# A change to a kernel

A Trainium2 kernel in raw Bass. Each change is traced through the code before it is run; then its result is given, and at the end why.

## The inputs

From the reference program:

~~~python
D_MODEL = 1024
BATCH = 1
SEQ = 512
DEPTH = 1
MEM_LEN = 256
HEAD_DIM = 64
EPS = 1e-6
A_HEADS = 6
A_PATTERNS = ((128, 1), (512, 4), (2048, 16))
N_BUCKETS = 32
REL_MAX_DIST = 2048
B_HEADS = 4
B_KEY_DIM = 64
B_VAL_DIM = 96
B_CHUNK = 64
C_HEADS = 4
N_EXPERTS = 64
TOP_K = 8
N_GROUPS = 8
TOPK_GROUPS = 4
EXPERT_HIDDEN = 256
SHARED_HIDDEN = 256
ROUTED_SCALE = 2.5
MOE_BLOCK = 128
A_WIDTH = A_HEADS * HEAD_DIM
B_QK_WIDTH = B_HEADS * B_KEY_DIM
B_WIDTH = B_HEADS * B_VAL_DIM
C_WIDTH = C_HEADS * HEAD_DIM
N_BRANCHES = 3
IN_SPLITS = (A_WIDTH, A_WIDTH, A_WIDTH, B_QK_WIDTH, B_QK_WIDTH, B_WIDTH, B_WIDTH, C_WIDTH, N_BRANCHES * D_MODEL)
IN_WIDTH = sum(IN_SPLITS)
kernel_name = 'hybrid_dilated_hgrn2_memxattn_moe_block'
_drawn_inputs = setup_inputs
def setup_inputs(seed: int = 0) -> dict:
    key = jax.random.key(seed)
    ks = jax.random.split(key, 24)
    f32 = jnp.float32
    def nrm(k, shape, scale):
        return jax.random.normal(k, shape, f32) * scale
    def gain(k, shape):
        return 1.0 + 0.02 * jax.random.normal(k, shape, f32)
    L = DEPTH
    return {
        'x': nrm(ks[0], (BATCH, SEQ, D_MODEL), 1.0),
        'mem': nrm(ks[1], (BATCH, MEM_LEN, D_MODEL), 1.0),
        'attn_norm_g': gain(ks[2], (L, D_MODEL)),
        'w_in': nrm(ks[3], (L, D_MODEL, IN_WIDTH), D_MODEL ** -0.5),
        'q_norm_a': gain(ks[4], (L, HEAD_DIM)),
        'k_norm_a': gain(ks[5], (L, HEAD_DIM)),
        'rel_bias': nrm(ks[6], (N_BUCKETS, A_HEADS), 0.1),
        'lb_logits': nrm(ks[7], (DEPTH + 1, B_QK_WIDTH), 0.5),
        'out_norm_b': gain(ks[8], (L, B_WIDTH)),
        'mem_norm_g': gain(ks[9], (L, D_MODEL)),
        'w_mem_kv': nrm(ks[10], (L, D_MODEL, 2 * C_WIDTH), D_MODEL ** -0.5),
        'q_norm_c': gain(ks[11], (L, HEAD_DIM)),
        'k_norm_c': gain(ks[12], (L, HEAD_DIM)),
        'w_branch_a': nrm(ks[13], (L, A_WIDTH, D_MODEL), A_WIDTH ** -0.5),
        'w_branch_b': nrm(ks[14], (L, B_WIDTH, D_MODEL), B_WIDTH ** -0.5),
        'w_branch_c': nrm(ks[15], (L, C_WIDTH, D_MODEL), C_WIDTH ** -0.5),
        'w_out': nrm(ks[16], (L, D_MODEL, D_MODEL), D_MODEL ** -0.5),
        'ffn_norm_g': gain(ks[17], (L, D_MODEL)),
        'w_router': nrm(ks[18], (L, D_MODEL, N_EXPERTS), D_MODEL ** -0.5),
        'router_bias': nrm(ks[19], (L, N_EXPERTS), 0.01),
        'w_exp_up': nrm(ks[20], (L, N_EXPERTS, D_MODEL, 2 * EXPERT_HIDDEN), D_MODEL ** -0.5),
        'w_exp_down': nrm(ks[21], (L, N_EXPERTS, EXPERT_HIDDEN, D_MODEL), EXPERT_HIDDEN ** -0.5),
        'w_shared_up': nrm(ks[22], (L, D_MODEL, 2 * SHARED_HIDDEN), D_MODEL ** -0.5),
        'w_shared_down': nrm(ks[23], (L, SHARED_HIDDEN, D_MODEL), SHARED_HIDDEN ** -0.5),
    }
def setup_inputs(seed=0):
    import zlib
    import numpy as np
    out = dict(_drawn_inputs(seed))
    spreads = {}
    factors = {'q_norm_a': 3.409, 'mem_norm_g': 2.954, 'q_norm_c': 3.559}
    for name, (base, spread) in spreads.items():
        noise = np.random.default_rng([zlib.crc32(name.encode()), seed]).standard_normal(out[name].shape)
        drawn = base * np.exp(spread * noise) if base else spread * noise
        out[name] = __import__('jax').numpy.asarray(drawn.astype(out[name].dtype))
    for name, factor in factors.items():
        out[name] = (out[name] * factor).astype(out[name].dtype)
    return out
~~~

## The kernel

This version passes the check below. Parts that the changes do not touch are left out, as marked.

~~~python
from contextlib import ExitStack
import numpy as np
import concourse.bass as bass
from concourse import mybir
F32 = mybir.dt.float32
F32R = mybir.dt.float32r
I32 = mybir.dt.int32
U32 = mybir.dt.uint32
ALU = mybir.AluOpType
ACT = mybir.ActivationFunctionType
AX = mybir.AxisListType
P = 128
D, T, M = 1024, 512, 256
KD, NT, NM = D // P, T // P, M // P
HD = 64
AW, BK, BV, CW = 6 * HD, 4 * HD, 4 * 96, 4 * HD
VD = 96
EPS = 1e-6
LEVELS = 7
E, FH = 64, 256
# ... lines 21 to 23 left out
SPAN = T + P
QA, KA, VA, QB, IB, OG, QC, GATES = 0, 384, 768, 1152, 1664, 2048, 2432, 2688
A_PAIRS, C_PAIRS = 3, 2
# ... lines 27 to 38 stand in the diff
    level = np.where(c >= r, np.bitwise_xor(r, c), 1000)
    square = np.stack([r == c, r + c == P - 1, np.broadcast_to(c, (P, P)), r < c, np.ones((P, P)), level], 1)
    d = T - 1 - np.arange(SPAN)
    times = ((d >= 0) & (d <= 128)).astype(int) + ((d >= 0) & (d % 4 == 0)) + ((d >= 0) & (d % 16 == 0))
    far = 16 + (np.log(np.maximum(d, 1).astype(np.float32) / np.float32(16)) / np.float32(np.log(128.0))
                * np.float32(16)).astype(np.int32)
# ... lines 45 to 52 stand in the diff
    }
def ahead(n, last):
    return min(max(BLOCKS * (TURN - n) - LEAD, 0), BLOCKS) if last else BLOCKS
def view(a, *shape):
    names = "abcd"[:len(shape)]
    return a if len(shape) == 1 else a.rearrange(
        f"p ({' '.join(names)}) -> p {' '.join(names)}", **dict(zip(names[1:], shape[1:])))
def bcast(a, *shape):
    return a.broadcast_to(list(shape))
def build(nc, io, out, const, u_dram, table_dram, debug=None):
    ctx = ExitStack()
    with ctx:
        def sem(name):
# ... lines 66 to 70 left out
        def at(offset, *shape):
            return view(arena[:, offset:offset + int(np.prod(shape))], *shape)
        def take(*shape):
            offset = top[0]
            top[0] += int(np.prod(shape))
            assert top[0] <= words, top[0]
# ... lines 77 to 82 stand in the diff
        x_at = take(NT, D)
        x_tok = at(x_at, NT, D)
        hT_at = take(KD, T)
        bias_at = take(6, T)
        bias = at(bias_at, 6, T)
        ring_at = take(3, KD, T)
        gates_at = take(3 * KD, T)
# ... lines 90 to 94 left out
        ib_at, og_at = take(NT, BV), take(NT, BV)
        ib, og = at(ib_at, NT, BV), at(og_at, NT, BV)
        qc = at(take(NT, CW), NT, CW)
        staging_at = take(2, NT, P)
# ... lines 99 to 101 left out
        logits_at = take(2, T)
# ... lines 103 to 127 left out
        ro = [at(ib_at + n * 256, NT, E) for n in range(16)]
        (score, choice, masked, masked2, picked, weight, place) = ro[0:7]
        router_bias = at(ib_at + 11 * 256, E)
        rs = at(ib_at + 11 * 256 + E, 1024)
        def rounded(name, offset, *shape):
            n = int(np.prod(shape))
            tensor = nc.alloc_sbuf_tensor_at(name, [P, n], F32R, offset=arena_base + 4 * offset)
            return view(tensor[:, 0:n], *shape)
# ... lines 136 to 145 left out
        s_down_w = at(logits_at, 2, D)
        front_raw = [arena[:, ring_at + 2048 * n:ring_at + 2048 * (n + 1)] for n in range(2)]
# ... lines 148 to 168 stand in the diff
        eps = small[:, 298:299]
        ps = [ctx.enter_context(nc.psum_tensor(f"bank{n}", [P, 512], F32)) for n in range(8)]
        c_in = [sem(f"const_in{n}") for n in range(12)]
        x_in = [sem(f"x_in{t}") for t in range(NT)]
        mem_in = sem("mem_in")
        front_in = [sem(f"front_in{s}") for s in range(2)]
        front_high, front_low, front_used = map(sem, ("front_high", "front_low", "front_used"))
        f_done, f_high, f_low, gains_done, gains_out = map(sem, ("f_done", "f_high", "f_low", "gains_done", "gains_out"))
# ... lines 177 to 179 left out
        v_step = sem("v_step")
# ... lines 181 to 188 left out
        qk_done, max_ready, exp_done, pT_done, pT_out, pv_done, y_done = map(
            sem, ("qk_done", "max_ready", "exp_done", "pT_done", "pT_out", "pv_done", "y_done"))
        gate_done, gate_tanh, gate_out = map(sem, ("gate_done", "gate_tanh", "gate_out"))
        x_again, s_down_in = sem("x_again"), sem("s_down_in")
        yT_done, yT_high, yT_low, mix_done, mix_taken, mixed, mixT_high, mixT_low = map(
            sem, ("yT_done", "yT_high", "yT_low", "mix_done", "mix_taken", "mixed", "mixT_high", "mixT_low"))
        x1_done, x1_ready, x1_squared, x1_rooted, u_ready = map(sem, ("x1_done", "x1_ready", "x1_squared", "x1_rooted", "u_ready"))
        u_stored, uT_done, uT_high, uT_low, router_high, router_low = map(
            sem, ("u_stored", "uT_done", "uT_high", "uT_low", "router_high", "router_low"))
        r_done, r_tanh, r_turned, picked_ready, place_done, routed = map(sem, ("r_done", "r_tanh", "r_turned", "picked_ready", "place_done", "routed"))
        s_up, s_tanhed, s_hidden, s_hidT_done, s_hidT_out, s_down, out_ready, out_stored = map(
# ... lines 200 to 211 stand in the diff
        def block_shape(w):
            if w < G0:
# ... lines 214 to 228 left out
        for kind, k in plan:
            if kind == "group":
                units += [(groups[k][0], t) for t in range(tiles_of.get(groups[k][0], NT))]
            elif kind not in ("level", "increments"):
                units.append((kind, k))
        number = {u: n for n, u in enumerate(units)}
# ... lines 235 to 240 stand in the diff
            if w < G0:
                return (unit_done, group_done(w // 2)) if w % 2 else (front_used, w // 2 + 1)
# ... lines 243 to 249 left out
        def _(sp):
            for t in range(NT):
                sp.dma_start(x_tok[:, t, :], io["x"][0, t * P:(t + 1) * P, :]).then_inc(x_in[t], 16)
            for name, r0 in (("attn_norm_g", 0), ("mem_norm_g", 8), ("lb_logits", 20)):
                src = io[name].rearrange("a (k p) -> (a k) p", p=P)
# ... lines 255 to 286 left out
            for h in range(6):
                src = bass.AP(table_dram.tensor, h * SPAN, [[1, P], [1, T]])
# ... lines 289 to 292 left out
            with sp.Fori(0, (B0 - G0) // 2 - 1) as i:
                for q in range(2):
                    sp.wait_ge(front_low, i * 2 + (G0 + q + 1))
                    src = w_in[:, :, bass.ds(i * 512 + (GATES + 256 * (q + 2)), 256)]
                    sp.dma_start(raw_block(G0 + q), src).then_inc(front_in[q], 16)
# ... lines 298 to 300 left out
            sp.wait_ge(max_ready, A_PAIRS * UNITS)
            sp.dma_start(ffn_gain, bcast(io["ffn_norm_g"], P, D)).then_inc(c_in[11], 16)
# ... lines 303 to 309 stand in the diff
                sp.wait_ge(u_ready, t + 1)
                sp.dma_start(u_dram[t * P:(t + 1) * P, :], u_tok[:, t, :]).then_inc(u_stored, 16)
            sp.wait_ge(x1_done, 2 * NT)
# ... lines 313 to 351 left out
        def _(pool):
            pool.memset(eps, EPS).then_inc(c_in[8], 1)
            pool.wait_ge(c_in[8], 1)
            pool.memset(rel[32:33, :], 1.0).then_inc(c_in[8], 1)
            for n, name in enumerate(("q_norm_a", "k_norm_a", "q_norm_c", "k_norm_c")):
                for half in range(2):
                    pool.dma_start(gain_rows[16 + n:17 + n, half * HD:(half + 1) * HD], io[name]).then_inc(c_in[1], 16)
# ... lines 359 to 419 stand in the diff
                return nc.scalar.activation(o, i, ACT.Copy, **kw)
            def high_block(w):
                if w >= S0:
                    act.wait_ge(*((mixed, KD) if w == S0 else (x1_done, 2 * NT)))
# ... lines 424 to 433 left out
            nc.scalar.activation(small[:, 6:10], small[:, 0:4], ACT.Sqrt, bias=eps,
                                 scale=1.0 / D).then_inc(x_rooted, 1)
# ... lines 436 to 585 left out
            for t in range(NT):
# ... lines 587 to 590 left out
                nc.scalar.activation(small[:, 6 + t:7 + t], small[:, t:t + 1], ACT.Sqrt, bias=eps,
                                     scale=1.0 / D).then_inc(x1_rooted, 1)
# ... lines 593 to 599 left out
            nc.scalar.activation(r_sig[0:E, :], ps[4][0:E, :], ACT.Tanh, scale=0.5).then_inc(r_tanh, 1)
            for t in range(NT):
                act.wait_ge(s_up, t + 1)
                nc.scalar.activation(s_hid[:, t, :], ps[t][:, 0:FH], ACT.Tanh, scale=0.5).then_inc(s_tanhed, 1)
            def shared():
                for t in range(NT):
                    act.wait_ge(s_hidT_done, t + 1)
# ... lines 607 to 621 stand in the diff
                act.wait_ge(gT_done, m + 1)
                for half in range(2):
                    copy(gatheredT[:, n % 2, 0, 4 * half:4 * half + 4, :],
                         view(ps[half][:, 0:4 * ROWS], 4, ROWS)).then_inc(gT_high, 1)
            def gate_tanh_of(n, m, used):
                act.wait_ge(block_used, used)
                nc.scalar.activation(e_tanh[0:ROWS, n % 2, :], ps[2 + 3 * (n % 2)][0:ROWS, 0:FH], ACT.Tanh,
                                     scale=0.5).then_inc(tanh_done, 1)
# ... lines 630 to 635 left out
            def expert(n, m, u, round0, start=False, last=False):
                q, blocks = BLOCKS * n + LEAD, ahead(n, last)
                act.wait_ge(hidT_done, m + 1)
                copy(hidT[:, n % 2, 0, :], ps[3][:, 0:2 * ROWS]).then_inc(hidT_high, 1)
                if not start:
                    result(n + 1, m - 1, u + 2)
                for j in range(min(blocks, 2)):
                    high(q + j, u + (LEAD + j), round0)
                if not last or n + 1 < TURN:
                    gate_tanh_of(n + 1, m + 1, u + 4)
                if not last or n + 2 < TURN:
# ... lines 647 to 657 stand in the diff
                high(3, u0 + 3, rounds)
                gate_tanh_of(0, m0, u0 + 2)
                high_tokens(1, m0 + 1)
                high(4, u0 + 4, rounds)
                for n in range(TURN):
                    expert(n, m0 + n, u0 + BLOCKS * n, rounds, start=n == 0)
                with act.Fori(1, E // TURN - 1) as g:
                    for n in range(TURN):
                        expert(n, m0 + (g * TURN + n), u0 + (g * (BLOCKS * TURN) + BLOCKS * n), rounds + g * 2)
                last = E - TURN
                for n in range(TURN):
                    expert(n, m0 + (last + n), u0 + BLOCKS * (last + n), rounds + last // 2, last=True)
                result(TURN - 1, m0 + (E - 1), u0 + BLOCKS * E)
            expert_pass(0, 0, 0, shared)
            fullest = act.value_load(most_i[0:1, 0:1], min_val=0, max_val=T)
# ... lines 673 to 679 stand in the diff
            steps = [0]
            def then(ins):
                steps[0] += 1
                ins.then_inc(v_step, 1)
                dve.wait_ge(v_step, steps[0])
# ... lines 685 to 867 left out
                def then(ins):
                    k[0] += 1
                    ins.then_inc(v_step, 1)
                    dve.wait_ge(v_step, base + k[0])
# ... lines 872 to 965 left out
            def shared_hidden(t):
                dve.wait_ge(s_tanhed, t + 1)
                then(v.scalar_tensor_tensor(s_hid[:, t, :], s_hid[:, t, :], 1.0, ps[t][:, 0:FH], ALU.add, ALU.mult))
                v.scalar_tensor_tensor(s_hid[:, t, :], s_hid[:, t, :], 0.5, ps[t][:, FH:2 * FH], ALU.mult,
                                       ALU.mult).then_inc(s_hidden, 1)
            def shared():
                def take_down(t):
                    for half in range(2):
                        dve.wait_ge(s_down, 2 * t + half + 1)
                        x_v = x_tok[:, t, half * 512:(half + 1) * 512]
                        ins = v.tensor_tensor(x_v, x_v, ps[(2 * t + half) % 4][:, :], ALU.add)
                        if half:
# ... lines 978 to 991 stand in the diff
            best = view(rs[:, 0:256], NT * GROUPS, 8)
            for n in range(NT * GROUPS):
# ... lines 994 to 1026 left out
            v.tensor_scalar(picked, masked2, 2 * MASKED, None, ALU.is_lt).then_inc(picked_ready, 1)
            dve.wait_ge(picked_ready, 1)
            then(v.tensor_tensor(weight, score, picked, ALU.mult))
# ... lines 1030 to 1048 stand in the diff
                v.tensor_tensor(both[:, 1], raw[q % RAW], both[:, 0].bitcast(F32), ALU.subtract).then_inc(low_done, 1)
            def low_tokens(n, m):
                for half in range(2):
                    dve.wait_ge(gT_high, m * 2 + half + 1)
# ... lines 1053 to 1081 stand in the diff
                q, blocks = BLOCKS * n + LEAD, ahead(n, last)
                dve.wait_ge(hidT_high, m + 1)
                parts = hidT[:, n % 2, :, :]
# ... lines 1085 to 1124 stand in the diff
                    expert(n, m0 + n, n, u0 + BLOCKS * n)
                with dve.Fori(1, E // TURN - 1) as g:
                    for n in range(TURN):
                        expert(n, m0 + (g * TURN + n), g * TURN + n, u0 + (g * (BLOCKS * TURN) + BLOCKS * n))
# ... lines 1129 to 1142 stand in the diff
            tr = nc.tensor.transpose
            def products(bank, left, right, first, last):
                for q, (a, b) in enumerate(((0, 0), (1, 0), (0, 1))):
                    ins = mm(bank, left[a], right[b], start=first and q == 0, stop=last and q == 2)
                return ins
            def feature_major(f):
                if f >= 4:
                    pe.wait_ge(f_low, f - 3)
                src, tiles, k = (xn, NT, f) if f < KD else (mem, NM, f - KD)
# ... lines 1152 to 1154 left out
            def group(g, n):
                name, _, width = groups[g]
# ... lines 1157 to 1401 left out
            def shared():
                def turn_hidden(t):
                    pe.wait_ge(s_hidden, t + 1)
                    if t == 0:
                        pe.wait_ge(routed, 1)
                    elif t >= 2:
                        pe.wait_ge(s_hidT_out, t - 1)
                    for f in range(2):
                        last = tr(ps[6 - t % 2][:, f * P:(f + 1) * P], s_hid[:, t, f * P:(f + 1) * P], ident)
# ... lines 1411 to 1437 stand in the diff
                    last = tr(ps[k // 4][:, (k % 4) * ROWS:(k % 4 + 1) * ROWS], gathered[0:ROWS, n % 2, k * P:(k + 1) * P],
                              ident[0:ROWS, 0:ROWS])
                last.then_inc(gT_done, 1)
            def up(n, m, u):
                pe.wait_ge(gT_low, m * 2 + 2)
                for j in range(2):
                    pe.wait_ge(low_done, u + (j + 1))
                    both = split[(BLOCKS * n + j) % SPLIT]
                    for kk in range(4):
                        k = 4 * j + kk
# ... lines 1448 to 1460 stand in the diff
                    transpose_tokens(n + 2, m + 2, turn + (n + 2) // 2)
                pe.wait_ge(low_done, u + 3)
                pe.wait_ge(hidT_low, m + 1)
                if not isinstance(m, int) or m >= 1:
                    pe.wait_ge(y_ready, m)
                both = split[(BLOCKS * n + 2) % SPLIT]
                for half in range(2):
                    for f in range(2):
# ... lines 1469 to 1499 stand in the diff
def kernel(**inputs):
    import concourse.bacc as _bacc
    from concourse.bass_utils import run_bass_kernel_spmd as _run
    nc = _bacc.Bacc("TRN2", target_bir_lowering=False, num_devices=1)
    arrays, io, const = {}, {}, {}
    inputs["w_branches"] = np.concatenate([np.asarray(inputs[f"w_branch_{n}"])[0] for n in "abc"], 0)
    for name in _INS:
        a = np.ascontiguousarray(inputs[name])
        arrays[f"in_{name}_dram"] = a
        io[name] = nc.dram_tensor(f"in_{name}_dram", a.shape, mybir.dt.from_np(a.dtype), kind="ExternalInput").ap()
    for name, a in shape_constants().items():
        arrays[f"const_{name}_dram"] = a
        const[name] = nc.dram_tensor(f"const_{name}_dram", a.shape, mybir.dt.from_np(a.dtype), kind="ExternalInput").ap()
    out = nc.dram_tensor("out_0_dram", (1, T, D), F32, kind="ExternalOutput").ap()
    u_dram = nc.dram_tensor("u_rows", (T, D), F32).ap()
    table_dram = nc.dram_tensor("distance_table", (6, SPAN), F32).ap()
# ... lines 1516 to 1518 left out
~~~

## The check

Each version is built for the chip and then run in the instruction-level simulator with its race detector on. The run must end, and the outputs must be finite and agree with the reference within bounds. A version can fail by a data race, a semaphore race, a deadlock, NaN or inf, wrong values, a read of memory that it has not written, or a refusal by the build. The simulator fills memory that was never written with NaN and refuses most reads of bytes that still belong to an earlier tile.

## Change 1, to the kernel above

~~~diff
--- before.py
+++ after.py
@@ -27,12 +27,17 @@
 UNITS = 2 * NT
 EARLY = 3 * KD - (A_PAIRS + C_PAIRS) * UNITS // 2
 ROWS = 96
+DMA_ENGINES = 16
+SHARE = ROWS // DMA_ENGINES
 PASSES = -(-T // ROWS)
 TURN = 4
 BLOCKS = 3
 RAW, SPLIT = 6, 6
 LEAD = 5
 NO_TOKEN = 4096.0
+PER = P // DMA_ENGINES
+SETS = E // PER
+TO_INT = 12582912.0
 def shape_constants():
     i = np.arange(P)
     r, c = i[:, None], i[None, :]
@@ -45,8 +50,14 @@
     bucket = np.where(d < 16, d, np.minimum(far, 31))
     hot = (bucket[None, :] == np.arange(32)[:, None]) & (times > 0)[None, :]
     last = np.where(times > 0, np.log(np.maximum(times, 1)), MASKED)
-    tokens = np.stack([i + P * t - NO_TOKEN for t in range(NT)], 1)
+    tokens = np.stack([i + P * t - NO_TOKEN for t in range(NT) for _ in range(SETS)], 1)
+    engine, turn, share = np.arange(DMA_ENGINES), np.arange(TURN), np.arange(SHARE)
+    dealt_to = (engine[None, :] - turn[:, None] * (DMA_ENGINES // TURN)) % DMA_ENGINES
+    own = i[:, None] // DMA_ENGINES == np.arange(P // DMA_ENGINES)[None, :]
+    fold = np.arange(ROWS)[None, None, :] == (i[:, None] % DMA_ENGINES * SHARE + share[None, :])[:, :, None]
+    deal = np.concatenate([fold.reshape(P, SHARE * ROWS), np.broadcast_to(dealt_to.reshape(1, -1), (P, TURN * DMA_ENGINES)), own], 1)
     return {
+        "deal": np.ascontiguousarray(deal, dtype=np.float32),
         "square": np.ascontiguousarray(square, dtype=np.float32),
         "bucket": np.concatenate([hot, last[None, :]], 0).astype(np.float32),
         "tokens": np.ascontiguousarray(tokens, dtype=np.float32),
@@ -77,6 +88,8 @@
             return offset
         square = at(take(6, P), 6, P)
         ident, flip, counting, before, ones, level = (square[:, n, :] for n in range(6))
+        index = at(take(E), E).bitcast(U32)
+        slot_w = at(take(E), E)
         gains = at(take(32), 32)
         lb = at(take(8), 8)
         small = at(take(320), 320)
@@ -148,21 +161,29 @@
         front_split = [rounded(f"front_split{n}", ring_at + 4096 * (n + 1), 2, 2048) for n in range(2)]
         s_up_split = [rounded(f"s_up_split{n}", o, 2, 2048) for n, o in enumerate((gates_at + 8192, gates_at))]
         r_sig = at(ib_at + 2 * 256, T)
-        route_in = rounded("route_in", ib_at + 7 * 256, NT, E, 4)
+        w_high = rounded("w_high", ib_at + 7 * 256, NT, E)
+        w_low = ro[8]
+        p_hi, p_lo = ro[2], ro[3]
+        deal_in = at(bias_at + 2048, SHARE * ROWS + TURN * DMA_ENGINES + PER)
+        fold = rounded("fold", logits_at + 2048, SHARE, ROWS)
+        deal_more = at(logits_at + 2048 + SHARE * ROWS, TURN * DMA_ENGINES + PER)
+        dealt_to = view(deal_more[:, 0:TURN * DMA_ENGINES], TURN, DMA_ENGINES)
+        own = deal_more[:, TURN * DMA_ENGINES:TURN * DMA_ENGINES + PER]
+        lo_hot = rounded("lo_hot", gates_at + 4096, NT, E, DMA_ENGINES)
+        half_words = 2 * SETS * SHARE * 3 * PER
+        hi_hot = [rounded(f"hi_hot{h}", o, 2 * SETS, SHARE * 3, PER)
+                  for h, o in enumerate((bias_at, staging_at + 2 * D - half_words))]
+        own_part = rounded("own_part", ib_at, SHARE, 3, E)
         raw = [at(ring_at + 2048 * n, 4, 512) for n in (2, 3, 4, 5, 0, 1)]
         split = [rounded(f"split{n}", o, 2, 4, 512) for n, o in
                  enumerate((gates_at, gates_at + 4096, gates_at + 8192, hT_at, ka_at, x_at))]
         gathered = at(staging_at, 2, D)
         y_out = at(logits_at, 2, D)
-        select = rounded("select", logits_at + 2048, 2, NT, ROWS)
         gatheredT = rounded("gatheredT", bias_at, 2, 2, KD, ROWS)
-        hidT = rounded("hidT", logits_at + 2048 + 2 * NT * ROWS, 2, 2, 2 * ROWS)
+        hidT = rounded("hidT", logits_at + 2048 + 768, 2, 2, 2 * ROWS)
         hid = at(qa_at, 2, FH)
         e_tanh = at(qa_at + 512, 2, FH)
         e_act = at(qa_at + 1024, 2, FH)
-        index = small[:, 300:304].bitcast(U32)
-        add_index = small[:, 292:296].bitcast(U32)
-        slot_w = small[:, 304:308]
         most = small[:, 308:309]
         most_i = small[:, 309:310].bitcast(I32)
         rel = small[:, 312:318]
@@ -200,12 +221,13 @@
             sem, ("s_up", "s_tanhed", "s_hidden", "s_hidT_done", "s_hidT_out", "s_down", "out_ready", "out_stored"))
         raw_in = [sem(f"raw_in{s}") for s in range(RAW)]
         high_done, low_done, block_used = sem("high_done"), sem("low_done"), sem("block_used")
-        sel_ready, route_done, index_ready = map(sem, ("sel_ready", "route_done", "index_ready"))
+        place_split, hot_ready, set_done, own_ready, folded, index_ready = map(
+            sem, ("place_split", "hot_ready", "set_done", "own_ready", "folded", "index_ready"))
         gather_in = [sem(f"gather_in{n}") for n in range(2)]
         gT_done, gT_high, gT_low = map(sem, ("gT_done", "gT_high", "gT_low"))
         tanh_done, act_ready, hid_ready, hidT_done, hidT_high, hidT_low = map(
             sem, ("tanh_done", "act_ready", "hid_ready", "hidT_done", "hidT_high", "hidT_low"))
-        y_ready, added, cleared = map(sem, ("y_ready", "added", "cleared"))
+        y_ready, added = map(sem, ("y_ready", "added"))
         groups = [("qf", QB, 512), ("qa", QA, AW), ("ka", KA, AW), ("va", VA, AW), ("ib", IB, BV), ("og", OG, BV),
                   ("kv", None, 2 * CW), ("qc", QC, CW)]
         G0, B0, O0, S0 = 16, 28, 32, 36
@@ -235,6 +257,10 @@
         token_major = {"qa": (qa, AW), "ka": (ka, AW), "va": (va, AW), "ib": (ib, BV), "og": (og, BV), "qc": (qc, CW)}
         def group_done(g):
             return number[groups[g][0], tiles_of.get(groups[g][0], NT) - 1] + 1
+        def one(e):
+            return slice(e, e + 1) if isinstance(e, int) else bass.ds(e, 1)
+        def set_bank(g):
+            return ((ps[4], 144 * g), (ps[7], 144 * (g - 3)), (ps[6 - g % 2], 256))[min(g // 3, 2)]
         def score_at(c, h):
             return (c // 2 * 2 + h % 2) * 4 + c % 2 * 2 + h // 2
         def used(w):
@@ -303,7 +329,8 @@
             sp.dma_start(x_tok[:, :, :], io["x"][0].rearrange("(t p) d -> p t d", p=P)).then_inc(x_again, 16)
             sp.wait_ge(yT_done, KD)
             sp.dma_start(router_bias, bcast(io["router_bias"], P, E)).then_inc(c_in[9], 16)
-            sp.dma_start(rs[:, 616:620], const["tokens"]).then_inc(c_in[9], 16)
+            sp.dma_start(rs[:, 616:616 + NT * SETS], const["tokens"]).then_inc(c_in[9], 16)
+            sp.dma_start(deal_in, const["deal"]).then_inc(c_in[9], 16)
             for w in range(O0, S0 + 2):
                 load_block(w)
             for t in range(NT):
@@ -359,61 +386,51 @@
             pool.dma_start(rel[0:32, :], io["rel_bias"]).then_inc(c_in[5], 16)
             pool.dma_start(bucket[0:33, :], const["bucket"]).then_inc(c_in[6], 16)
             pool.dma_start(out_norm, bcast(io["out_norm_b"], P, BV)).then_inc(c_in[7], 16)
-            pool.wait_ge(y_done, (A_PAIRS + C_PAIRS) * UNITS)
-            pool.wait_ge(x1_done, 2 * NT)
-            pool.memset(gathered[:, :, :], 0.0).then_inc(cleared, 1)
             bound = pool.to_reg(T - 1)
-            count = pool.alloc_register("experts_done")
+            out_rows = out.rearrange("a t d -> (a t) d")
+            turn = pool.alloc_register("passes_done")
             target = pool.alloc_register("wait_value")
-            out_rows = out.rearrange("a t d -> (a t) d")
-            def wait_count(semaphore, scale, plus):
-                pool.reg_mul(target, count, scale) if scale != 1 else pool.reg_mov(target, count)
-                pool.reg_add(target, target, plus)
-                pool.wait_ge(cleared, 1)
-                pool.wait_ge(semaphore, target)
-            def gather(n, ahead):
-                wait_count(index_ready, 1, ahead + 1)
-                if ahead >= 2:
-                    wait_count(gT_done, 1, ahead - 1)
-                pool.indirect_dma_start(gathered[0:ROWS, n % 2, :], None, u_dram,
-                                        bass.IndirectOffsetOnAxis(ap=index[0:ROWS, n % 4:n % 4 + 1], axis=0),
-                                        bounds_check=bound, oob_is_err=False).then_inc(gather_in[n % 2], 16)
-            def scatter(n, first=False):
-                wait_count(y_ready, 1, 1)
-                if not first:
-                    wait_count(added, 16, 0)
-                pool.indirect_dma_start(out_rows, bass.IndirectOffsetOnAxis(ap=add_index[0:ROWS, n % 4:n % 4 + 1], axis=0),
-                                        y_out[0:ROWS, n % 2, :], None, bounds_check=bound, oob_is_err=False,
+            def wait_pass(semaphore, r, scale, plus):
+                if isinstance(r, int):
+                    pool.wait_ge(semaphore, plus)
+                else:
+                    pool.reg_mul(target, turn, scale)
+                    pool.reg_add(target, target, plus)
+                    pool.wait_ge(index_ready, 1)
+                    pool.wait_ge(semaphore, target)
+            def gather(e, r):
+                if e >= 2:
+                    wait_pass(gT_done, r, E, e - 1)
+                pool.indirect_dma_start(gathered[0:ROWS, e % 2, :], None, u_dram,
+                                        bass.IndirectOffsetOnAxis(ap=index[0:ROWS, e:e + 1], axis=0),
+                                        bounds_check=bound, oob_is_err=False).then_inc(gather_in[e % 2], 16)
+            def scatter(e, r):
+                wait_pass(y_ready, r, E, e + 1)
+                if not isinstance(r, int) or e >= 1:
+                    wait_pass(added, r, 16 * E, 16 * e)
+                pool.indirect_dma_start(out_rows, bass.IndirectOffsetOnAxis(ap=index[0:ROWS, e:e + 1], axis=0),
+                                        y_out[0:ROWS, e % 2, :], None, bounds_check=bound, oob_is_err=False,
                                         compute_op=ALU.add).then_inc(added, 16)
-                pool.reg_add(count, count, 1)
-            def expert_pass(first):
-                gather(0, 0)
-                gather(1, 1)
-                gather(2, 2)
-                for n in range(TURN):
-                    gather(n + 3, 3)
-                    if first and n == 0:
+            def expert_pass(r):
+                wait_pass(index_ready, r, 1, 1)
+                for e in range(3):
+                    gather(e, r)
+                for e in range(E):
+                    if e + 3 < E:
+                        gather(e + 3, r)
+                    if isinstance(r, int) and e == 0:
                         pool.wait_ge(out_stored, 16 * NT)
-                    scatter(n, first and n == 0)
-                with pool.Fori(1, E // TURN - 1):
-                    for n in range(TURN):
-                        gather(n + 3, 3)
-                        scatter(n)
-                for n in range(TURN):
-                    if n + 3 < TURN:
-                        gather(n + 3, 3)
-                    scatter(n)
-            pool.reg_mov(count, 0)
-            pool.wait_ge(cleared, 1)
+                    scatter(e, r)
+                wait_pass(added, r, 16 * E, 16 * E)
             pool.wait_ge(u_stored, 16 * NT)
-            expert_pass(True)
+            expert_pass(0)
+            pool.reg_mov(turn, 0)
             fullest = pool.value_load(most_i[0:1, 0:1], min_val=0, max_val=T)
-            pool.wait_ge(added, 16 * E)
             with pool.If(fullest > ROWS):
                 with pool.Fori(1, PASSES) as r:
                     with pool.If(fullest > r * ROWS):
-                        expert_pass(False)
-                        wait_count(added, 16, 0)
+                        pool.reg_add(turn, turn, 1)
+                        expert_pass(r)
         @block.scalar
         def _(act):
             def copy(o, i, **kw):
@@ -607,15 +624,16 @@
                     if t >= 2:
                         act.wait_ge(s_down, 2 * (t - 1))
                     copy(s_hidT[t % 2], ps[6 - t % 2][:, 0:2 * P]).then_inc(s_hidT_out, 1)
-                    if t < 2:
-                        high(t, t, 0)
+                    if t == 0:
+                        high(0, 0, 0)
+                    elif t == 2:
+                        act.wait_ge(set_done, 1)
+                        high(1, 1, 0)
             def high(q, u, round0):
                 if isinstance(u, int) and u < SPLIT:
                     free = ((s_up, NT), (u_stored, 16 * NT), (s_up, NT), (s_up, NT), (s_up, NT),
                             (out_stored, 16 * NT))[u]
                     act.wait_ge(*free)
-                    if u == 1:
-                        act.wait_ge(uT_done, NT)
                 act.wait_ge(raw_in[q % RAW], round0 * 16 + 16 * (q // RAW + 1))
                 copy(split[q % SPLIT][:, 0], raw[q % RAW]).then_inc(high_done, 1)
             def high_tokens(n, m):
@@ -647,11 +665,12 @@
                     high_tokens(n + 2, m + 2)
                 if blocks > 2:
                     high(q + 2, u + (LEAD + 2), round0)
-            def expert_pass(m0, u0, rounds, between=None):
+            def expert_pass(m0, u0, rounds, between=None, r=0):
                 if between:
                     between()
                 else:
                     high(0, u0, rounds)
+                    act.wait_ge(set_done, r + 1)
                     high(1, u0 + 1, rounds)
                 high_tokens(0, m0)
                 high(2, u0 + 2, rounds)
@@ -673,7 +692,7 @@
             with act.If(fullest > ROWS):
                 with act.Fori(1, PASSES) as r:
                     with act.If(fullest > r * ROWS):
-                        expert_pass(r * E, r * (BLOCKS * E), r * (E // 2))
+                        expert_pass(r * E, r * (BLOCKS * E), r * (E // 2), r=r)
         @block.vector
         def _(dve):
             v = nc.vector
@@ -978,14 +997,18 @@
                             ins.then_inc(out_ready, 1)
                         else:
                             then(ins)
-                for t in range(NT):
-                    if t < 2:
-                        low(t, t)
-                    if t > 0:
-                        take_down(t - 1)
-                take_down(NT - 1)
+                take_down(0)
+                own_parts(0)
+                low(0, 0)
+                read_deal(0)
+                take_down(1)
+                low(1, 1)
+                take_down(2)
+                take_down(3)
+            dve.wait_ge(c_in[9], 48)
+            v.tensor_copy(fold, view(deal_in[:, 0:SHARE * ROWS], SHARE, ROWS))
+            v.tensor_copy(deal_more, deal_in[:, SHARE * ROWS:SHARE * ROWS + TURN * DMA_ENGINES + PER])
             dve.wait_ge(r_turned, 1)
-            dve.wait_ge(c_in[9], 32)
             r_ps = view(ps[5][:, 0:NT * E], NT, E)
             then(v.tensor_scalar(score, r_ps, 0.5, 0.5, ALU.mult, ALU.add))
             then(v.tensor_tensor(choice, score, bcast(router_bias[:, None, :], P, NT, E), ALU.add))
@@ -1030,19 +1053,53 @@
             then(v.tensor_reduce(rs[:, 608:612], weight, AX.X, ALU.add))
             then(v.reciprocal(rs[:, 612:616], rs[:, 608:612]))
             then(v.tensor_scalar(rs[:, 612:616], rs[:, 612:616], ROUTED_SCALE, None, ALU.mult))
-            then(v.memset(route_in.bitcast(F32), 0.0))
-            for t in range(NT):
-                v.tensor_scalar(route_in[:, t, :, 0], picked[:, t, :], 0.0, rs[:, 616 + t:617 + t], ALU.mult, ALU.add)
+            for t in range(NT):
                 last = v.tensor_scalar(weight[:, t, :], weight[:, t, :], rs[:, 612 + t:613 + t], 0.5, ALU.mult, ALU.mult)
             then(last)
-            then(v.tensor_copy(route_in[:, :, :, 1], weight))
-            then(v.tensor_tensor(route_in[:, :, :, 2], weight, route_in[:, :, :, 1].bitcast(F32), ALU.subtract))
+            then(v.tensor_copy(w_high, weight))
+            then(v.tensor_tensor(w_low, weight, w_high.bitcast(F32), ALU.subtract))
             dve.wait_ge(place_done, 1)
             p_v = view(ps[4][:, 256:256 + NT * E], NT, E)
             then(v.scalar_tensor_tensor(place, p_v, 1.0, picked, ALU.add, ALU.mult))
-            then(v.tensor_scalar(place, place, -1.0, None, ALU.add))
             then(v.tensor_reduce(most, ps[5][:, 256:256 + E], AX.X, ALU.max))
             v.tensor_copy(most_i, most).then_inc(routed, 1)
+            def split_place(r, shift):
+                def split_step(n, ins):
+                    ins.then_inc(place_split, 1)
+                    dve.wait_ge(place_split, r * 5 + n)
+                split_step(1, v.tensor_scalar(place, place, shift, None, ALU.add))
+                split_step(2, v.tensor_scalar(p_hi, place, 1.0 / DMA_ENGINES, -15.0 / 32.0, ALU.mult, ALU.add))
+                split_step(3, v.tensor_scalar(p_hi, p_hi, TO_INT, None, ALU.add))
+                split_step(4, v.tensor_scalar(p_hi, p_hi, -TO_INT, None, ALU.add))
+                split_step(5, v.scalar_tensor_tensor(p_lo, p_hi, -float(DMA_ENGINES), place, ALU.mult, ALU.add))
+            def engine_hot(t):
+                to = bcast(dealt_to[:, None, :, :], P, E // TURN, TURN, DMA_ENGINES)
+                lo = bcast(p_lo[:, t, :].rearrange("p (g n) -> p g n", n=TURN)[:, :, :, None], P, E // TURN, TURN, DMA_ENGINES)
+                v.tensor_tensor(lo_hot[:, t].rearrange("p (g n) s -> p g n s", n=TURN), to, lo, ALU.is_equal)
+            def share_hot(h):
+                def pair(a):
+                    return a[:, 2 * h:2 * h + 2, :].rearrange("p t (g e) -> p (t g) e", e=PER)
+                tokens = bcast(rs[:, 616 + 2 * SETS * h:616 + 2 * SETS * (h + 1), None], P, 2 * SETS, PER)
+                for k in range(SHARE):
+                    v.scalar_tensor_tensor(hi_hot[h][:, :, 3 * k, :], pair(p_hi), float(k), tokens, ALU.is_equal, ALU.mult)
+                    v.scalar_tensor_tensor(hi_hot[h][:, :, 3 * k + 1, :], pair(p_hi), float(k), pair(w_high.bitcast(F32)), ALU.is_equal,
+                                           ALU.mult)
+                    last = v.scalar_tensor_tensor(hi_hot[h][:, :, 3 * k + 2, :], pair(p_hi), float(k), pair(w_low), ALU.is_equal, ALU.mult)
+                last.then_inc(hot_ready, 1)
+            def own_parts(r):
+                dve.wait_ge(set_done, r + 1)
+                for g, sets in ((0, 3), (3, 3), (6, 1), (7, 1)):
+                    bank, c0 = set_bank(g)
+                    src = view(bank[:, c0:c0 + sets * 144], sets, SHARE * 3, PER)
+                    dst = own_part.rearrange("p k v (g e) -> p g (k v) e", e=PER)[:, g:g + sets]
+                    last = v.tensor_tensor(dst, src, bcast(own[:, None, None, :], P, sets, SHARE * 3, PER), ALU.mult)
+                last.then_inc(own_ready, 1)
+            def read_deal(r):
+                dve.wait_ge(folded, r + 1)
+                if not isinstance(r, int):
+                    dve.wait_ge(added, r * (16 * E))
+                v.tensor_reduce(slot_w[0:ROWS, :], ps[7][0:ROWS, E:3 * E].rearrange("p (v e) -> p e v", v=2), AX.X, ALU.add)
+                v.tensor_scalar(index[0:ROWS, :], ps[7][0:ROWS, 0:E], NO_TOKEN, None, ALU.add).then_inc(index_ready, 1)
             def low(q, u):
                 dve.wait_ge(high_done, u + 1)
                 both = split[q % SPLIT]
@@ -1053,29 +1110,14 @@
                     parts = gatheredT[:, n % 2, :, 4 * half:4 * half + 4, :]
                     v.tensor_tensor(parts[:, 1], view(ps[half][:, 0:4 * ROWS], 4, ROWS), parts[:, 0].bitcast(F32),
                                     ALU.subtract).then_inc(gT_low, 1)
-            def read_route(n, m):
-                dve.wait_ge(route_done, m + 1)
-                if not isinstance(m, int) or m >= 4:
-                    dve.wait_ge(gT_done, m - 3)
-                v.tensor_reduce(slot_w[0:ROWS, n % 4:n % 4 + 1], ps[7][0:ROWS, 1:3], AX.X, ALU.add)
-                v.tensor_scalar(index[0:ROWS, n % 4:n % 4 + 1], ps[7][0:ROWS, 0:1], NO_TOKEN, None,
-                                ALU.add).then_inc(index_ready, 1)
-            def choose(n, m, e):
-                if not isinstance(m, int) or m >= 2:
-                    dve.wait_ge(route_done, m - 1)
-                v.tensor_tensor(select[:, n % 2, :, :], bcast(counting[:, None, 0:ROWS], P, NT, ROWS),
-                                bcast(place[:, :, bass.ds(e, 1)], P, NT, ROWS), ALU.is_equal).then_inc(sel_ready, 1)
-            def hidden(n, m):
+            def hidden(n, m, e):
                 bank = ps[2 + 3 * (n % 2)]
                 dve.wait_ge(tanh_done, m + 1)
                 v.scalar_tensor_tensor(e_act[0:ROWS, n % 2, :], e_tanh[0:ROWS, n % 2, :], 1.0, bank[0:ROWS, 0:FH], ALU.add,
                                        ALU.mult).then_inc(act_ready, 1)
-                if not isinstance(m, int) or m >= 4:
-                    dve.wait_ge(added, m * 16 - 48)
-                v.tensor_copy(add_index[0:ROWS, n % 4:n % 4 + 1], index[0:ROWS, n % 4:n % 4 + 1])
                 dve.wait_ge(act_ready, m + 1)
                 v.scalar_tensor_tensor(hid[0:ROWS, n % 2, :].rearrange("p (k f) -> p f k", k=2),
-                                       e_act[0:ROWS, n % 2, :].rearrange("p (f k) -> p f k", k=2), slot_w[0:ROWS, n % 4:n % 4 + 1],
+                                       e_act[0:ROWS, n % 2, :].rearrange("p (f k) -> p f k", k=2), slot_w[0:ROWS, one(e)],
                                        bank[0:ROWS, FH:2 * FH].rearrange("p (f k) -> p f k", k=2), ALU.mult,
                                        ALU.mult).then_inc(hid_ready, 1)
             def expert(n, m, e, u, last=False):
@@ -1085,40 +1127,45 @@
                 v.tensor_tensor(parts[:, 1], ps[3][:, 0:2 * ROWS], parts[:, 0].bitcast(F32), ALU.subtract).then_inc(hidT_low, 1)
                 if blocks > 0:
                     low(q, u + LEAD)
-                if not last or n + 3 < TURN:
-                    read_route(n + 3, m + 3)
-                if not last:
-                    choose(n + 4, m + 4, e + 4)
                 if blocks > 1:
                     low(q + 1, u + (LEAD + 1))
                 if not last or n + 1 < TURN:
-                    hidden(n + 1, m + 1)
+                    hidden(n + 1, m + 1, e + 1)
                 if not last or n + 2 < TURN:
                     low_tokens(n + 2, m + 2)
                 if blocks > 2:
                     low(q + 2, u + (LEAD + 2))
-            def expert_pass(m0, u0, between=None):
-                choose(0, m0, 0)
-                choose(1, m0 + 1, 1)
-                if between:
+            def expert_pass(m0, u0, r=0):
+                if isinstance(r, int):
+                    split_place(0, -1.0)
+                    dve.wait_ge(u_stored, 16 * NT)
+                    dve.wait_ge(uT_done, NT)
+                    engine_hot(0)
+                    engine_hot(1)
                     shared_hidden(0)
                     shared_hidden(1)
-                read_route(0, m0)
-                read_route(1, m0 + 1)
-                choose(2, m0 + 2, 2)
-                if between:
+                    engine_hot(2)
+                    engine_hot(3)
                     shared_hidden(2)
+                    share_hot(0)
                     shared_hidden(3)
-                    between()
+                    share_hot(1)
+                    shared()
                 else:
+                    split_place(r, -float(ROWS))
+                    dve.wait_ge(block_used, r * (BLOCKS * E))
+                    for t in range(NT):
+                        engine_hot(t)
+                    share_hot(0)
+                    share_hot(1)
+                    own_parts(r)
+                    read_deal(r)
                     low(0, u0)
                     low(1, u0 + 1)
                 low_tokens(0, m0)
-                read_route(2, m0 + 2)
-                choose(3, m0 + 3, 3)
                 low(2, u0 + 2)
                 low(3, u0 + 3)
-                hidden(0, m0)
+                hidden(0, m0, 0)
                 low_tokens(1, m0 + 1)
                 low(4, u0 + 4)
                 for n in range(TURN):
@@ -1129,14 +1176,12 @@
                 last = E - TURN
                 for n in range(TURN):
                     expert(n, m0 + (last + n), last + n, u0 + BLOCKS * (last + n), True)
-            expert_pass(0, 0, shared)
+            expert_pass(0, 0)
             fullest = dve.value_load(most_i[0:1, 0:1], min_val=0, max_val=T)
             with dve.If(fullest > ROWS):
                 with dve.Fori(1, PASSES) as r:
                     with dve.If(fullest > r * ROWS):
-                        v.tensor_scalar(place, place, -float(ROWS), None, ALU.add).then_inc(v_step, 1)
-                        dve.wait_ge(v_step, r + steps[0])
-                        expert_pass(r * E, r * (BLOCKS * E))
+                        expert_pass(r * E, r * (BLOCKS * E), r)
         @block.tensor
         def _(pe):
             mm = nc.tensor.matmul
@@ -1411,27 +1456,40 @@
                     last.then_inc(s_hidT_done, 1)
                 pe.wait_ge(s_down_in, 16)
                 turn_hidden(0)
-                pe.wait_ge(s_hidden, NT)
                 for t in range(NT):
                     if t + 1 < NT:
                         turn_hidden(t + 1)
                     pe.wait_ge(s_hidT_out, t + 1)
-                    if t >= 2:
+                    if t < 2:
+                        pe.wait_ge(s_hidden, 2 * t + 2)
+                    else:
                         pe.wait_ge(out_ready, t - 1)
                     for half in range(2):
                         for f in range(2):
                             last = mm(ps[(2 * t + half) % 4][:, :], s_hidT[t % 2][:, f * P:(f + 1) * P],
                                       s_down_w[:, f, half * 512:(half + 1) * 512], start=f == 0, stop=f == 1)
                         last.then_inc(s_down, 1)
+                    if t == 0:
+                        deal_sets(0)
+                    elif t == 1:
+                        deal_fold(0)
                 pe.wait_ge(out_ready, NT)
-            def route(n, m, e):
-                pe.wait_ge(sel_ready, m + 1)
-                if not isinstance(m, int) or m >= 1:
-                    pe.wait_ge(index_ready, m)
-                for t in range(NT):
-                    last = mm(ps[7][0:ROWS, 0:4], select[:, n % 2, t, :],
-                              route_in[:, t, bass.ds(e, 1), :].rearrange("p a b -> p (a b)"), start=t == 0, stop=t == NT - 1)
-                last.then_inc(route_done, 1)
+            def deal_sets(r):
+                pe.wait_ge(hot_ready, r * 2 + 2)
+                if not isinstance(r, int):
+                    pe.wait_ge(y_ready, r * E)
+                for g in range(SETS):
+                    bank, c0 = set_bank(g)
+                    for t in range(NT):
+                        last = mm(bank[:, c0:c0 + 144], lo_hot[:, t, PER * g:PER * (g + 1), :].rearrange("p e s -> p (e s)"),
+                                  hi_hot[t // 2][:, t % 2 * SETS + g].rearrange("p k e -> p (k e)"), start=t == 0, stop=t == NT - 1)
+                last.then_inc(set_done, 1)
+            def deal_fold(r):
+                pe.wait_ge(own_ready, r + 1)
+                for k in range(SHARE):
+                    last = mm(ps[7][0:ROWS, 0:3 * E], fold[:, k, :], own_part[:, k].rearrange("p v e -> p (v e)"),
+                              start=k == 0, stop=k == SHARE - 1)
+                last.then_inc(folded, 1)
             def transpose_tokens(n, m, turn):
                 pe.wait_ge(gather_in[n % 2], turn * 16 + 16)
                 for k in range(KD):
@@ -1448,13 +1506,11 @@
                         last = products(ps[2 + 3 * (n % 2)][0:ROWS, :], [gatheredT[:, n % 2, part, k, :] for part in range(2)],
                                         [both[:, part, kk, :] for part in range(2)], k == 0, k == KD - 1)
                     last.then_inc(block_used, 1)
-            def expert(n, m, e, u, turn, last_turn=False):
+            def expert(n, m, u, turn, last_turn=False):
                 pe.wait_ge(hid_ready, m + 1)
                 for f in range(2):
                     last = tr(ps[3][:, f * ROWS:(f + 1) * ROWS], hid[0:ROWS, n % 2, f * P:(f + 1) * P], ident[0:ROWS, 0:ROWS])
                 last.then_inc(hidT_done, 1)
-                if not last_turn or n + 3 < TURN:
-                    route(n + 3, m + 3, e + 3)
                 if not last_turn or n + 1 < TURN:
                     up(n + 1, m + 1, u + BLOCKS)
                 if not last_turn or n + 2 < TURN:
@@ -1469,31 +1525,30 @@
                         last = products(ps[4 + 2 * half][0:ROWS, :], [hidT[:, n % 2, part, f * ROWS:(f + 1) * ROWS] for part in range(2)],
                                         [both[:, part, 2 * f + half, :] for part in range(2)], f == 0, f == 1)
                 last.then_inc(block_used, 1)
-            def expert_pass(m0, u0, pair0, between=None):
-                route(0, m0, 0)
-                route(1, m0 + 1, 1)
-                if between:
+            def expert_pass(m0, u0, pair0, r=0):
+                if isinstance(r, int):
                     shared_up(NT - 1)
-                    between()
+                    shared()
+                else:
+                    deal_sets(r)
+                    deal_fold(r)
                 transpose_tokens(0, m0, pair0)
-                route(2, m0 + 2, 2)
                 up(0, m0, u0)
                 transpose_tokens(1, m0 + 1, pair0)
                 for n in range(TURN):
-                    expert(n, m0 + n, n, u0 + BLOCKS * n, pair0)
+                    expert(n, m0 + n, u0 + BLOCKS * n, pair0)
                 with pe.Fori(1, E // TURN - 1) as g:
                     for n in range(TURN):
-                        expert(n, m0 + (g * TURN + n), g * TURN + n, u0 + (g * (BLOCKS * TURN) + BLOCKS * n),
-                               pair0 + g * (TURN // 2))
+                        expert(n, m0 + (g * TURN + n), u0 + (g * (BLOCKS * TURN) + BLOCKS * n), pair0 + g * (TURN // 2))
                 last = E - TURN
                 for n in range(TURN):
-                    expert(n, m0 + (last + n), last + n, u0 + BLOCKS * (last + n), pair0 + last // 2, True)
-            expert_pass(0, 0, 0, shared)
+                    expert(n, m0 + (last + n), u0 + BLOCKS * (last + n), pair0 + last // 2, True)
+            expert_pass(0, 0, 0)
             fullest = pe.value_load(most_i[0:1, 0:1], min_val=0, max_val=T)
             with pe.If(fullest > ROWS):
                 with pe.Fori(1, PASSES) as r:
                     with pe.If(fullest > r * ROWS):
-                        expert_pass(r * E, r * (BLOCKS * E), r * (E // 2))
+                        expert_pass(r * E, r * (BLOCKS * E), r * (E // 2), r)
 _INS = ['x', 'mem', 'attn_norm_g', 'w_in', 'q_norm_a', 'k_norm_a', 'rel_bias', 'lb_logits', 'out_norm_b',
         'mem_norm_g', 'w_mem_kv', 'q_norm_c', 'k_norm_c', 'w_branches', 'w_out',
         'ffn_norm_g', 'w_router', 'router_bias', 'w_exp_up', 'w_exp_down', 'w_shared_up', 'w_shared_down']
~~~

### Trace

1. Hunks in order.
- Constants: DMA_ENGINES 16, SHARE 6, PER 8, SETS 8, TO_INT.
- `shape_constants`: `tokens` grows to 32 columns; new `deal` has 576 + 64 + 8 = 648 columns.
- `index` and `slot_w` become 64-word arena tiles.
- Tiles: `w_high`, `w_low`, `p_hi`, `p_lo`, `deal_in`, `fold`, `deal_more`, `lo_hot`, `hi_hot`, `own_part` arrive; `route_in`, `select` and `add_index` go.
- Semaphores: place_split, hot_ready, set_done, own_ready and folded arrive; sel_ready, route_done and cleared go.
- `one` and `set_bank` (ps[4], ps[7], ps[6], ps[5]) are added. SP loads 32 token columns and `deal`.
- Pool: memset removed, passes unrolled over 64 experts, index static.
- ACT: high(1) moves to t == 2, behind `set_done`.
- DVE: one batch computation of all indices; `own_parts` and `read_deal` sit inside `shared()`.
- PE: `deal_sets` after t = 0's products, `deal_fold` after t = 1's; per-expert `route` removed; the `s_hidden` wait is split.

2. Does the arithmetic pick the right slot? For place 16h+l, `p_hi` is round(h + l/16 - 0.46875). l=0 gives h-0.469 and l=15 gives h+0.469, so both round to h. An unpicked token has place -1: -0.531 rounds to -1, which matches no k in 0..5. In pass 1 it is -97, giving -7, also no match. Each step is stored separately and waited on through place_split (5r+n). An expert with turn n sends lo to engine (lo+4n)%16, and `fold` puts engine s, share k on row 6s+k, at most 95. The mapping is one to one.

3. Set product shapes: stationary `lo_hot` is [128, 128] as (e s), moving `hi_hot` is [128, 144] as (k v, e), output partition 16e+s. `own` keeps e' = partition//16. `own_part` is (k, v, 64), so g has stride 8 and (k v) has stride 64. The fold yields [96, 192]: tokens, then high, then low weights. `read_deal` reads 0:64 as tokens and 64:192 as weights. An empty slot gives 0+4096, out of bounds and skipped, with weight 0. The values agree.

4. Overlaps. `own_part` is ib_at+0..1152, over ro[0] to part of ro[4]; place (1536), w_high (1792) and w_low (2048) survive for later passes. p_hi and p_lo die there but are rebuilt by `split_place(r, -96)`. `lo_hot` is gates_at+4096..8192, which is split[1]. DVE waits u_stored and uT_done first, and ACT fills split[1] only after set_done. `hi_hot[0]` is bias_at..+2304 and covers part of `deal_in` (+2048..2696), whose two copies precede it on DVE with waited instructions between. `fold` and `deal_more` end at logits_at+2696, below hidT at +2816.

5. Without the memset, is `gathered` written before skipped rows are read? `hi_hot[1]` runs from staging_at-256 to staging_at+2048, covering all 2048 words of `gathered` with finite values. Its low end is rs[960:1024], above tokens at 616..648. Gathers wait for index_ready, which follows folded and hence the PE reads. This closes. Earlier users of `fold`'s and `deal_in`'s bytes are in lines left out.

6. Pool counts. First pass: gather e waits gT_done e-1, scatter e waits y_ready e+1 and added 16e. Pass 1: turn = 1, index_ready 2, gT_done 64+e-1, added 1024+16e. `read_deal(r)` waits added 1024r before rewriting `index`. In the last trips e+3 < 64 stops gathers at 63. The counts close.

7. Deadlock? PE's `deal_sets(0)` needs hot_ready 2, which DVE gives before entering `shared()`. take_down(0) needs s_down 2, raised before `deal_sets`. own_parts gives own_ready, PE folds after t=1, and read_deal proceeds. ACT's t=2 waits s_down 2 and set_done 1, both met, then high(1) lets low(1,1) go. No cycle.

8. Operand legality: three free dimensions in `engine_hot` and `own_parts` fit the 3-D patterns. The one new form is a [96,1] scalar at `bass.ds(e,1)`; the Trainium skill does not say whether a register offset is refused there.

9. PSUM banks in pass 0, in PE's order. turn_hidden(0) writes ps[6][:,0:256]; turn_hidden(1) writes ps[5][:,0:256]; `s_hidT_out` 1 is awaited; the t=0 products go to ps[0] and ps[1]; then `deal_sets(0)`. Set 7 gives `ps[6 - g % 2]` = ps[5] at 256:400. ACT reads ps[5][:,0:256] in `copy(s_hidT[1], ps[5]...)`, which raises s_hidT_out to 2. Has PE waited for 2? Not yet: that wait comes at t=1, after `deal_sets`. hot_ready comes from DVE, which waits on s_tanhed, older than this copy. Nothing orders ACT's read of ps[5] with PE's write of it. Columns are disjoint, but the Trainium skill's PSUM page says the conflict is per bank and quadrant, different columns included.

10. Does the other side hold? After set_done, DVE's `own_parts(0)` reads ps[6][:,256:400]. PE goes straight to turn_hidden(2), waiting s_hidden 3 and s_hidT_out 1, both satisfied, and writes ps[6][:,0:256]. own_ready is awaited only in `deal_fold`, after t=1's products. So PE's write and DVE's read of ps[6] are unordered too. ACT's copy of ps[6] for t=2 waits s_hidT_done 3 and s_down 2, also unordered with that DVE read. ps[5] for turn_hidden(3) is safe, since deal_fold precedes it.

11. Later passes: PE waits y_ready 64r and hot_ready 2r+2, covering ps[4], ps[6] and ps[5]; ps[7] is covered by own_ready and index order. No such pair appears there. In `shared`, t=0 products need s_hidden 2 for ps[0] and ps[1], and t=1 needs s_hidden 4 for ps[2] and ps[3]; both suffice.

12. Weighing: arithmetic, counts and SBUF reuse close. The ps[5] and ps[6] sharing does not: three cross-engine pairs in one bank lack an order. Byte ranges never meet and the likely timing separates some pairs, so a check by bytes or by actual overlap might stay quiet. A check of bank order meets these pairs first. The forecast is a PSUM bank conflict, with a pass as the main alternative.

Verdict before the run: it fails with a data race (chance of passing: 40 in 100).

### Result

The version failed with a data race.

~~~text
PsumBankConflict: PSUM bank conflict (core 0): PE WRITE(bank5) and the earlier Activation READ(bank5) both use PSUM bank 5, partitions 0-31, and nothing orders them: the earlier instruction is Activation instruction #286 and engine PE is only synchronized with Activation instructions through #284.
Prior Instruction I-2288 : ACT Activation wait:S[s_hidT_done]>=2 out=[dt.float32@arena_set+38376:[[53200, 128], [1, 256]]] in=[dt.float32@bank5_set:[[512, 128], [1, 256]], 0, 1, 0] func=ActivationFunctionType.Copy  update:S[s_hidT_out]++1
Current Instruction I-7603 :  PE Matmult out=[dt.float32@bank5_set+256:[[512, 128], [1, 144]]] in=[dt.float32r@hi_hot0_70_set+1008:[[2304, 128], [1, 144]], dt.float32r@lo_hot_69_set+896:[[4096, 128], [1, 128]]] start_tensor_calc=True stop_tensor_calc=False tile_size=(128, 128) tile_position=(0, 0) 
~~~

## Trying a fix

Trace step 9 found it: I-7603 is set 7's PE write at `bank5_set+256`, and I-2288 is Activation's t = 1 copy, #286, while PE knows Activation only through #284. PE needs `s_hidT_out` 2. Step 10's `ps[6]` pairs need `own_ready` before `turn_hidden(2)`.

~~~diff
--- before.py
+++ after.py
@@ -1452,4 +1452,5 @@
                     elif t >= 2:
                         pe.wait_ge(s_hidT_out, t - 1)
+                        pe.wait_ge(own_ready, 1)
                     for f in range(2):
                         last = tr(ps[6 - t % 2][:, f * P:(f + 1) * P], s_hid[:, t, f * P:(f + 1) * P], ident)
@@ -1477,5 +1478,7 @@
             def deal_sets(r):
                 pe.wait_ge(hot_ready, r * 2 + 2)
-                if not isinstance(r, int):
+                if isinstance(r, int):
+                    pe.wait_ge(s_hidT_out, 2)
+                else:
                     pe.wait_ge(y_ready, r * E)
                 for g in range(SETS):
~~~

The first wait puts Activation's `ps[5]` copy before set 7 and, through `set_done`, before DVE's read. The second puts DVE's `ps[6]` read before PE's transposes and the t = 2 copy. Neither closes a cycle: the t = 1 copy needs only `s_hidT_done` 2 and the inputs of `high(0, 0, 0)`, and `own_parts(0)` needs only `s_down` 2 and `set_done` 1. A second fault in reused SBUF bytes, or in left-out lines, is the remaining risk; a pass is likelier. Chance of passing: 80 in 100.

The patched version passed the check.

The run confirms that both waits together clear the check; neither was tested alone, and the patched version was not run on a chip. By the code the patch cures the fault and keeps the batch of set products. It gives up two overlaps: sets 0 to 6 wait for a copy that concerns set 7, and `turn_hidden(2)` waits for `own_parts(0)`. The first wait could stand just before set 7.

## Why change 1 failed

The deciding rule is in the message and on the Trainium skill's PSUM page: accesses by two engines to one bank and quadrant need an order, even at disjoint columns. Overlap on a chip raises `PSUM_COLLISION` and can corrupt the copy's data, so the fault can give wrong results there; no version was run on a chip. Before the change there were no set products in these banks: `route` wrote `ps[7]`.

The trace in hindsight. The forecast was right, by the reported cause, and step 9 decided it. Step 12 is false in "three cross-engine pairs": there are four. The missed one is ACT's t = 1 copy of `ps[5]` against DVE's `own_parts(0)` read of set 7, which awaits only `set_done`. Step 10's `ps[6]` pairs are unordered by the code, though the message does not name them; the patched version orders all four. Step 8's doubt about a [96,1] scalar at `bass.ds(e,1)` is settled for build and simulator, since the patched version keeps it. Step 5 left earlier users of the bytes of `fold` and `deal_in` to omitted lines; the patched version keeps that placement too.

To carry over. When new matmuls are placed between existing steps and borrow free columns of a PSUM bank, list every other engine's access to that bank in the same quadrants, at any column. Check that each is ordered against the new write: for an earlier access, the writer must have waited by that point, not one iteration later; a later access must wait for the write. Then do the same for each new read of the bank, against other engines' reads as well as their writes.
